# A change to a kernel

A Trainium2 kernel in raw Bass. Each change is traced through the code before it is run; then its result is given, and at the end why.

## The inputs

From the reference program:

~~~python
D_MODEL = 1024
BATCH = 1
SEQ = 1024
DEPTH = 1
PLE_DIM = 256
N_HEADS = 16
N_KV_HEADS = 2
HEAD_DIM = 64
GROUP = N_HEADS // N_KV_HEADS
ATTN_WIDTH = N_HEADS * HEAD_DIM
KV_WIDTH = N_KV_HEADS * HEAD_DIM
CONV_WIDTH = D_MODEL
CONV_KERNEL = 31
WINDOW = 128
BLOCK = 128
ROPE_DIM = HEAD_DIM // 4
ROPE_THETA = 500000.0
N_BRANCH = 2
EPS = 1e-6
MAX_POS_OFFSET = 1024
COL_SIZES = (CONV_WIDTH, CONV_WIDTH, CONV_WIDTH,
             ATTN_WIDTH, KV_WIDTH, KV_WIDTH, ATTN_WIDTH,
             D_MODEL, D_MODEL)
IN_WIDTH = sum(COL_SIZES)
kernel_name = "hybrid_conformer_conv_swa_sink_gated_merge"
_drawn_inputs = setup_inputs
def setup_inputs(seed: int = 0) -> dict:
    key = jax.random.key(seed)
    ks = jax.random.split(key, 20)
    f32 = jnp.float32
    x = jax.random.normal(ks[0], (BATCH, SEQ, D_MODEL), f32)
    p = jax.random.normal(ks[1], (DEPTH, BATCH, SEQ, PLE_DIM), f32)
    offsets = jax.random.randint(ks[2], (BATCH, 1), 0, MAX_POS_OFFSET, dtype=jnp.int32)
    positions = offsets + jnp.arange(SEQ, dtype=jnp.int32)[None, :]
    w_in = jax.random.normal(ks[3], (DEPTH, D_MODEL, IN_WIDTH), f32) * D_MODEL ** -0.5
    ln_pre = 1.0 + 0.05 * jax.random.normal(ks[4], (DEPTH, D_MODEL), f32)
    ln_post = 1.0 + 0.05 * jax.random.normal(ks[5], (DEPTH, D_MODEL), f32)
    w_dw = jax.random.normal(ks[6], (DEPTH, CONV_KERNEL, CONV_WIDTH), f32) * CONV_KERNEL ** -0.5
    b_dw = 0.02 * jax.random.normal(ks[7], (DEPTH, CONV_WIDTH), f32)
    conv_ln_g = 1.0 + 0.05 * jax.random.normal(ks[8], (DEPTH, CONV_WIDTH), f32)
    conv_ln_b = 0.02 * jax.random.normal(ks[9], (DEPTH, CONV_WIDTH), f32)
    w_pw = jax.random.normal(ks[10], (DEPTH, CONV_WIDTH, CONV_WIDTH), f32) * CONV_WIDTH ** -0.5
    sinks = 0.5 * jax.random.normal(ks[11], (DEPTH, N_HEADS), f32)
    w_br_conv = jax.random.normal(ks[12], (DEPTH, CONV_WIDTH, D_MODEL), f32) * CONV_WIDTH ** -0.5
    w_br_attn = jax.random.normal(ks[13], (DEPTH, ATTN_WIDTH, D_MODEL), f32) * ATTN_WIDTH ** -0.5
    w_out = jax.random.normal(ks[14], (DEPTH, D_MODEL, D_MODEL), f32) * D_MODEL ** -0.5
    w_ple_gate = jax.random.normal(ks[15], (DEPTH, D_MODEL, D_MODEL), f32) * D_MODEL ** -0.5
    w_ple_proj = jax.random.normal(ks[16], (DEPTH, PLE_DIM, D_MODEL), f32) * PLE_DIM ** -0.5
    return {"x": x, "p": p, "positions": positions, "w_in": w_in, "ln_pre": ln_pre,
            "ln_post": ln_post, "w_dw": w_dw, "b_dw": b_dw, "conv_ln_g": conv_ln_g,
            "conv_ln_b": conv_ln_b, "w_pw": w_pw, "sinks": sinks, "w_br_conv": w_br_conv,
            "w_br_attn": w_br_attn, "w_out": w_out, "w_ple_gate": w_ple_gate,
            "w_ple_proj": w_ple_proj}
def setup_inputs(seed=0):
    import zlib
    import numpy as np
    out = dict(_drawn_inputs(seed))
    spreads = {}
    factors = {'conv_ln_b': 4.323, 'sinks': 8.0}
    for name, (base, spread) in spreads.items():
        noise = np.random.default_rng([zlib.crc32(name.encode()), seed]).standard_normal(out[name].shape)
        drawn = base * np.exp(spread * noise) if base else spread * noise
        out[name] = __import__('jax').numpy.asarray(drawn.astype(out[name].dtype))
    for name, factor in factors.items():
        out[name] = (out[name] * factor).astype(out[name].dtype)
    return out
~~~

## The kernel

This version passes the check below. Parts that the changes do not touch are left out, as marked.

~~~python
from contextlib import ExitStack
import concourse.bass as bass
from concourse import mybir
F32 = mybir.dt.float32
F32R = mybir.dt.float32r
I32 = mybir.dt.int32
U32 = mybir.dt.uint32
ALU = mybir.AluOpType
ACT = mybir.ActivationFunctionType
AX_X = mybir.AxisListType.X
P = 128
D = 1024
S = 1024
KT = D // P
HALF = 512
# ... lines 16 to 18 left out
HEADS = 16
NB = S // P
HD = 64
EPS = 1e-6
SCALE = HD ** -0.5
NEG = -3.0e38
# ... lines 25 to 29 left out
C0 = 42
D0 = 50
# ... lines 32 to 38 left out
PLE_STEPS = 2
# ... lines 40 to 44 left out
def build(nc, dram):
    with ExitStack() as ctx:
        def sem(name):
            return ctx.enter_context(nc.semaphore(name))
        KB = 1024
        start = (nc.sbuf_base + 31) // 32 * 32
        RA, RB, RC, RD, RE = (start + 32 * KB * j for j in range(5))
        W = start + 160 * KB
        G = W + 24 * KB
        def at(name, shape, dt, offset):
            return nc.alloc_sbuf_tensor_at(name, [P] + shape, dt, offset=offset)
        h_hi = at("h_hi", [KT, S], F32R, RA)
        h_lo = at("h_lo", [KT, S], F32R, RB)
        ple_out = at("ple_out", [KT, S], F32, RB)
        conv = at("conv", [KT, S], F32, RC)
        qo = at("qo", [KT, S], F32, RD)
        p_raw = at("p_raw", [PLE_KT, S], F32, RD)
        p_hi = at("p_hi", [PLE_KT, S], F32R, RD + 8 * KB)
        p_lo = at("p_lo", [PLE_KT, S], F32R, RD + 16 * KB)
        u_size = (4 * (PAD + S) + 31) // 32 * 32
        u = [at(f"u{j}", [PAD + S], F32, RD + 32 * KB - u_size * (2 - j)) for j in range(2)]
        kdup = at("kdup", [2, S], F32, RE)
        vkeys = at("vkeys", [NB, P], F32, RE + 8 * KB)
        cos_t = at("cos_t", [S], F32, RE + 12 * KB)
        sin_t = at("sin_t", [S], F32, RE + 16 * KB)
# ... lines 70 to 80 stand in the diff
        c_hi = at("c_hi", [KT, S], F32R, RB)
        c_lo = at("c_lo", [KT, S], F32R, RC)
        y_hi = at("y_hi", [KT, S], F32R, RE)
        y_lo = at("y_lo", [KT, S], F32R, RD)
        m_hi = at("m_hi", [KT, S], F32R, RB)
        m_lo = at("m_lo", [KT, S], F32R, RA)
        wout = at("wout", [KT, S], F32, RC)
        x1_hi = at("x1_hi", [KT, S], F32R, RE)
# ... lines 89 to 91 left out
        w_hi = at("w_hi", [2, KT * P], F32R, W + 8 * KB)
        w_lo = at("w_lo", [2, KT * P], F32R, W + 16 * KB)
        tanh_t = at("tanh_t", [S], F32, G)
        diag = at("diag", [NB, P], F32, G)
        diag_ln = at("diag_ln", [NB, P], F32, G + 4 * KB)
        tanh_h = at("tanh_h", [HALF], F32, G + 2 * KB)
        ring_h = at("ring_h", [2, 2, HALF], F32, G + 4 * KB)
# ... lines 99 to 105 stand in the diff
        upper = at("upper", [P], F32, G + 21 * KB)
        upper_q = at("upper_q", [P], F32, G + 21 * KB + 512)
        cols = at("cols", [NCOL], F32, G + 22 * KB)
        small = G + 22 * KB + 4 * ((NCOL + 7) // 8 * 8)
        names = {}
        for name, n in (("half_g", KT), ("half_b", KT), ("mean_sq", 8), ("rstd", 8), ("expo", 8), ("sinks", 16),
                        ("smax", 16), ("nmax", 16), ("esink", 16), ("denom", 16), ("rden", 16)):
# ... lines 113 to 115 left out
        sinks, smax, nmax, esink, denom, rden = (names[n] for n in ("sinks", "smax", "nmax", "esink", "denom", "rden"))
        assert small <= nc.sbuf_usable_end
        psg = ctx.enter_context(nc.psum_tensor("psg", [P, 2, S], F32))
        psb = ctx.enter_context(nc.psum_tensor("psb", [P, 4, HALF], F32))
# ... lines 120 to 125 left out
        w_lo_ready = sem("w_lo_ready")
        tile_done = sem("tile_done")
        ps_free = [sem("ps_free0"), sem("ps_free1")]
        spilled = [sem("spilled0"), sem("spilled1")]
        ple_spilled = [sem(f"ple_spilled{k}") for k in range(KT)]
        gate_loaded = [sem("gate_loaded0"), sem("gate_loaded1")]
        tanh_ready = sem("tanh_ready")
# ... lines 133 to 149 left out
        bcast_done = sem("bcast_done")
        full_ready = sem("full_ready")
        hi_ready = sem("hi_ready")
        lo_ready = sem("lo_ready")
        conv_done = sem("conv_done")
# ... lines 155 to 162 stand in the diff
        rope_done = sem("rope_done")
        k_dup = sem("k_dup")
        v_turned = sem("v_turned")
        v_ready = sem("v_ready")
        scores_done = sem("scores_done")
        cur_copied = sem("cur_copied")
        prev_used = sem("prev_used")
        max_ready = sem("max_ready")
# ... lines 171 to 177 stand in the diff
        ln_tanh = sem("ln_tanh")
        ln_full = sem("ln_full")
        out_ready = sem("out_ready")
        stored = sem("stored")
        XT, PT, WALL, COLS, CONST, POS, SINKS, OUT = (dram[n] for n in (
# ... lines 183 to 190 stand in the diff
            def __init__(self, eng, s):
                self.eng, self.s, self.base, self.n = eng, s, 0, 0
            def step(self, ins):
                ins.then_inc(self.s, 1)
                self.n += 1
            def wait(self):
                self.eng.wait_ge(self.s, self.base + self.n)
            def enter(self, i, per, first=0):
                self.before, self.per = self.base + self.n, per
                self.base, self.n = (i - first) * per + self.before, 0
            def leave(self, times):
                assert self.n == self.per, (self.n, self.per)
                self.base, self.n = self.before + self.per * times, 0
# ... lines 204 to 209 left out
        def _(sp):
            def load_weights(step, slot, need=None):
                if need is not None:
                    sp.wait_ge(w_lo_ready, need)
                sp.dma_start(w_raw[:, slot, :], WALL[:, step, :]).then_inc(w_loaded[slot], 16)
# ... lines 215 to 222 left out
            sp.dma_start(ident[:], CONST[:, 0, :]).then_inc(consts_loaded, 16)
            sp.dma_start(cols[:], COLS).then_inc(consts_loaded, 16)
            sp.dma_start(upper[:], CONST[:, 1, :]).then_inc(consts_loaded, 16)
            sp.dma_start(upper_q[:], CONST[:, 2, :]).then_inc(consts_loaded, 16)
            sp.dma_start(sinks[:], SINKS).then_inc(consts_loaded, 16)
# ... lines 228 to 242 left out
        def _(pe):
            def product(slot, rhs_hi, rhs_lo, ready=None, kts=KT, wslot=0, wk=0, halves=(0, 1), beside=None):
                for k in range(kts):
# ... lines 246 to 250 left out
                    for n, (w, r) in enumerate(passes):
                        for h in halves:
                            mm = nc.tensor.matmul(psg[:, slot, h * HALF:(h + 1) * HALF],
# ... lines 254 to 257 left out
            def first_pair():
                order = [(0, 0)] + [(slot, k - slot) for k in range(1, KT - 2) for slot in range(2)]
                order += [(0, KT - 2), (0, KT - 1)] + [(1, k) for k in range(KT - 3, KT)]
                for slot, k in order:
# ... lines 262 to 266 left out
                    for n, (w, r) in enumerate(((w_hi, h_hi), (w_lo, h_hi), (w_hi, h_lo))):
                        for h in range(2):
                            mm = nc.tensor.matmul(psg[:, slot, h * HALF:(h + 1) * HALF], w[:, slot, k * P:(k + 1) * P],
# ... lines 270 to 273 left out
            def tile(a2, j, rhs_hi, rhs_lo, ready=None, halves=(0, 1), beside=None):
                pe.wait_ge(w_lo_ready, a2 * 2 + (j + PLE_STEPS + 1))
                pe.wait_ge(ps_free[j], a2 + 4)
                product(j, rhs_hi, rhs_lo, ready, wslot=j, halves=halves, beside=beside)
# ... lines 278 to 291 left out
            def mean_square(ready, count, blocks=range(NB)):
                pe.wait_ge(ready, count)
                for c in blocks:
                    mm = nc.tensor.matmul(psb[:, 2, c:c + 1], sums[:, c * P:(c + 1) * P], ones[:, 0:1],
                                          start=True, stop=True)
                mm.then_inc(msq_done, 1)
            def broadcast(n, banks=(0, 1), source=diag):
                pe.wait_ge(diag_ready, n)
                dg = source[:].rearrange("p c q -> p (c q)")
                for h, bank in enumerate(banks):
                    mm = nc.tensor.matmul(psb[:, bank, :], ones[:], dg[:, h * HALF:(h + 1) * HALF], start=True, stop=True)
                mm.then_inc(bcast_done, 1)
# ... lines 304 to 306 left out
            for t in range(KT):
                if t % 4 == 0:
                    pe.wait_ge(w_lo_ready, t // 4 + 1)
                if t >= 2:
                    pe.wait_ge(ps_free[t % 2], t // 2)
                product(t % 2, p_hi, p_lo, kts=PLE_KT, wslot=t // 4, wk=(t % 4) * PLE_KT,
                        beside=p_tile_ready if t == 0 else None)
# ... lines 314 to 318 left out
            pairs(A0 + 2, Q0, h_hi, h_lo)
            def turn_values(k):
                if k != 1:
                    return
                pe.wait_ge(ps_free[1], 4 + V_TILE // 2 + 1)
                for c in range(NB):
                    mm = nc.tensor.transpose(psb[:, 2 + c // 4, (c % 4) * P:(c % 4 + 1) * P], v_t[:, c * P:(c + 1) * P], ident[:])
                mm.then_inc(v_turned, 1)
# ... lines 327 to 416 stand in the diff
            tile(D0 // 2 + 3, 1, h_hi, h_lo, beside=lambda k: broadcast(2, source=diag_ln) if k == 1 else None)
            pairs(E0, F0, o_hi, o_lo, KT)
            pairs(F0, G0, c_hi, c_lo, 2 * KT)
            pairs(G0, H0, y_hi, y_lo, 3 * KT)
# ... lines 421 to 428 left out
        def _(pool):
            own = Chain(pool, pool_own)
            nc.gpsimd.memset(ones[:], 1.0).then_inc(init_done, 1)
            own.step(nc.gpsimd.memset(expo[:], -0.5))
            def rsqrt(n, c=slice(0, NB)):
                pool.wait_ge(msq_ready, n)
                own.wait()
# ... lines 436 to 440 left out
            own.wait()
            nc.gpsimd.tensor_scalar(cos_t[:], cos_t[:], -2.0, 1.0, ALU.mult, ALU.add).then_inc(trig_ready, 1)
            nc.gpsimd.tensor_scalar(sin_t[:], sin_t[:], cols[:, COL_SGN:COL_SGN + 1], None, ALU.mult).then_inc(trig_ready, 1)
# ... lines 444 to 449 left out
        def _(act):
            def settled():
                act.nop(nofuse=True)
            def high(a2, j):
                act.wait_ge(w_loaded[j % 2], (a2 + j // 2) * 16 + 32)
                act.wait_ge(tile_done, a2 * 2 + (j + KT - 1))
                nc.scalar.activation(w_hi[:, j % 2, :], w_raw[:, j % 2, :], ACT.Copy).then_inc(w_hi_ready, 1)
            def product_done(a2, j):
                act.wait_ge(tile_done, a2 * 2 + (j + KT + 1))
            def read_out(a2, j):
                act.wait_ge(ps_free[j], a2 + 5)
# ... lines 461 to 463 left out
            def spill(dst, slot):
                act.dma_start(dst, ring[:, slot, :]).then_inc(spilled[slot], 16)
# ... lines 466 to 518 left out
            def glu_and_merge(i, first=False):
# ... lines 520 to 522 left out
                nc.scalar.activation(tanh_t[:], psg[:, 0, :], ACT.Tanh, scale=0.5).then_inc(ps_free[0], 1)
# ... lines 524 to 526 left out
                if not first:
                    act.wait_ge(spilled[0], i * 16)
                nc.scalar.activation(ring[:, 0, :], psg[:, 0, :], ACT.Tanh, scale=0.5).then_inc(ps_free[0], 1)
                act.wait_ge(ps_free[0], i * 2 + 6)
# ... lines 531 to 533 left out
                if not first:
                    act.wait_ge(spilled[1], i * 16)
                nc.scalar.activation(ring[:, 1, :], psg[:, 1, :], ACT.Tanh, scale=0.5).then_inc(ps_free[1], 1)
                act.wait_ge(ps_free[1], i * 2 + 6)
# ... lines 538 to 542 left out
            nc.scalar.activation(v_t[:], cos_t[:], ACT.Sin, scale=0.5).then_inc(sin_ready, 1)
# ... lines 544 to 546 left out
            nc.scalar.activation(k_raw[:], psg[:, 0, :], ACT.Copy).then_inc(qk_raw, 1)
            high(K_TILE // 2, 2)
            product_done(K_TILE // 2, 1)
            act.wait_ge(trig_ready, 1)
            nc.scalar.activation(v_t[:], psg[:, 1, :], ACT.Copy).then_inc(ps_free[1], 1)
            def query_pair(i, conv_over=False):
                for j in range(2):
                    high(i + Q0 // 2, j + 1)
                    product_done(i + Q0 // 2, j)
                    if conv_over:
                        act.wait_ge(conv_done, KT + 1)
                    settled()
                    nc.scalar.activation(qo[:, i * 2 + j, :], psg[:, j, :], ACT.Copy).then_inc(qk_raw, 1)
            query_pair(0)
            act.wait_ge(rope_done, 1)
            for g in range(2):
                for half in range(2):
                    act.dma_start(kdup[half * HD:(half + 1) * HD, g, :], k_raw[g * HD:(g + 1) * HD, :]).then_inc(k_dup, 16)
            act.wait_ge(v_turned, 1)
            nc.scalar.activation(vkeys[:].rearrange("p c d -> p (c d)"), psb[:, 2:4, :].rearrange("p b s -> p (b s)"),
# ... lines 567 to 642 stand in the diff
                act.wait_ge(centred, c + 1)
                if c >= 2:
                    act.wait_ge(var_summed, c)
                nc.scalar.activation(ring[:, c % 2, :], conv[:, c, :], ACT.Square).then_inc(sq_made, 1)
            for m in range(KT):
                a2, j = (D0 + m) // 2, m % 2
                product_done(a2, j)
                act.wait_ge(full_ready, m + KT)
                nc.scalar.activation(tanh_t[:], psg[:, j, :], ACT.Tanh, scale=0.5).then_inc(tanh_ready, 1)
                high(a2, j + 2)
                act.wait_ge(full_ready, m + (KT + 1))
                split_high(o_hi, m, qo[:, m, :], 0.5)
# ... lines 655 to 657 left out
            def load_gate(r, slot, a2):
                act.wait_ge(ps_free[slot], a2 + 4)
                act.dma_start(ring[:, slot, :], GATES[:, r, :]).then_inc(gate_loaded[slot], 16)
            def norm_tanh(k):
# ... lines 662 to 664 left out
                nc.scalar.activation((tanh_t, work)[k % 2][:], conv[:, k, :], ACT.Tanh, bias=half_b[:, k:k + 1],
                                     scale=half_g[:, k:k + 1]).then_inc(ln_tanh, 1)
# ... lines 667 to 670 left out
            for m in range(KT):
                a2, j = (E0 + m) // 2, m % 2
                load_gate(m, j, a2)
                if m == 0:
                    act.wait_ge(tile_done, E0 + KT)
# ... lines 676 to 705 left out
            def w_out_tile(a2, j, m, h):
                half = slice(h * HALF, (h + 1) * HALF)
# ... lines 708 to 713 left out
            def x1_high(h, k):
                half = slice(h * HALF, (h + 1) * HALF)
# ... lines 716 to 719 left out
            def gate_tile(a2, j, m, h, more=True, again=True):
                half = slice(h * HALF, (h + 1) * HALF)
# ... lines 722 to 747 left out
        def _(dve):
            own = Chain(dve, vec)
            stt = nc.vector.scalar_tensor_tensor
            def product_done(a2, j):
                dve.wait_ge(tile_done, a2 * 2 + (j + KT + 1))
            def low(step, slot):
                dve.wait_ge(w_hi_ready, step + 1)
                nc.vector.tensor_tensor(w_lo[:, slot, :], w_raw[:, slot, :], w_hi[:, slot, :].bitcast(F32),
                                        ALU.subtract).then_inc(w_lo_ready, 1)
            def tile_low(t):
                low(t + PLE_STEPS, t % 2)
# ... lines 759 to 828 left out
            def conv_steps():
                for i in range(KT):
# ... lines 831 to 847 left out
                    own.wait()
                    nc.vector.tensor_tensor(acc, acc, work[:], ALU.add).then_inc(conv_done, 1)
# ... lines 850 to 861 left out
            def rope(t, slot, count, free):
                dve.wait_ge(qk_raw, count)
                dve.wait_ge(trig_ready, 2)
                dve.nop(nofuse=True)
                nc.vector.stream_shuffle(rtmp[:], psg[:, slot, :], swap).then_inc(ps_free[slot], 1)
                dve.wait_ge(ps_free[slot], free)
                own.step(nc.vector.tensor_tensor(rtmp[:], rtmp[:], sin_t[:], ALU.mult))
                own.step(nc.vector.tensor_tensor(t, t, cos_t[:], ALU.mult))
                own.wait()
                nc.vector.tensor_tensor(t, t, rtmp[:], ALU.add).then_inc(rope_done, 1)
            tile_low(Q0)
            taps(4)
            rope(k_raw[:], 0, 1, K_TILE // 2 + 5)
            for j in range(KT):
                tile_low(Q0 + 1 + j)
                taps(5 if j < 4 else 40)
                dve.wait_ge(rope_done, j + 1)
# ... lines 879 to 946 stand in the diff
            def add_to_variance(c):
                dve.wait_ge(sq_made, c + 1)
                dve.wait_ge(var_summed, c + 1)
                nc.vector.tensor_tensor(sums[:], sums[:], ring[:, c % 2, :], ALU.add).then_inc(var_summed, 1)
            own.wait()
            for m in range(KT):
# ... lines 953 to 959 stand in the diff
                nc.vector.tensor_tensor(qo[:, m, :], qo[:, m, :], work[:], ALU.mult).then_inc(full_ready, 1)
                if m < KT // 2:
                    centre(2 * m)
                    centre(2 * m + 1)
                split_low(o_lo, o_hi, m, qo[:, m, :], m + (KT + 1), 0.5)
# ... lines 965 to 969 left out
            def norm_scale(k):
                dve.wait_ge(bcast_done, 2)
                nc.vector.tensor_tensor(conv[:, k, :], conv[:, k, :], banks01, ALU.mult).then_inc(ln_scaled, 1)
            def norm_finish(k):
                dve.wait_ge(ln_tanh, k + 1)
                own.step(nc.vector.tensor_scalar(conv[:, k, :], conv[:, k, :], col("ln_g", k), col("ln_b", k), ALU.mult, ALU.add))
                own.wait()
                stt(conv[:, k, :], (tanh_t, work)[k % 2][:], 1.0, conv[:, k, :], ALU.add, ALU.mult).then_inc(ln_full, 1)
# ... lines 978 to 982 left out
            for m in range(KT):
# ... lines 984 to 994 left out
                stt(merged[:, m, :], ring[:, j, :], 1.0, psg[:, j, :], ALU.add, ALU.mult).then_inc(ps_free[j], 1)
                tile_low(E0 + m + 2)
            c_low(KT - 1)
            with dve.Fori(0, KT // 2) as i:
                for j in range(2):
# ... lines 1000 to 1002 left out
                    nc.vector.tensor_tensor(work[:], psg[:, j, :], ring[:, j, :], ALU.mult).then_inc(ps_free[j], 1)
# ... lines 1004 to 1017 left out
            def add_square(a2, j, m, h):
                half = slice(h * HALF, (h + 1) * HALF)
# ... lines 1020 to 1022 left out
            def x1_full(h, k):
                half = slice(h * HALF, (h + 1) * HALF)
# ... lines 1025 to 1029 left out
            def x1_low(h, k):
                half = slice(h * HALF, (h + 1) * HALF)
# ... lines 1032 to 1039 left out
            def gate_tile(a2, j, m, h):
                half = slice(h * HALF, (h + 1) * HALF)
# ... lines 1042 to 1074 left out
def kernel(x, p, positions, w_in, ln_pre, ln_post, w_dw, b_dw, conv_ln_g, conv_ln_b,
           w_pw, sinks, w_br_conv, w_br_attn, w_out, w_ple_gate, w_ple_proj):
# ... lines 1077 to 1084 left out
    first = np.stack([glu, val, gconv, gattn], axis=2).reshape(P, 4 * KT, KT * P)
    ple = k_major(np.asarray(w_ple_proj)[0]).reshape(P, PLE_STEPS, KT * P)
    weights = np.concatenate([ple, first, k, v, q, cgate, agate] +
                             [k_major(np.asarray(w)[0]) for w in (w_br_attn, w_pw, w_br_conv, w_out, w_ple_gate)], axis=1)
    per_tile = lambda a: np.asarray(a)[0].reshape(KT, P).T
    taps = np.asarray(w_dw)[0].reshape(TAPS, KT, P).transpose(2, 1, 0).reshape(P, KT * TAPS)
    dim = np.arange(P) % HD
    inv = np.where(dim < 16, (500000.0 ** (-(dim % 8) / 8.0)), 0.0).astype(np.float32)
    sgn = np.where(dim < 8, -1.0, 1.0).astype(np.float32)
    cols = np.concatenate([per_tile(a) for a in (ln_pre, ln_post, conv_ln_g, conv_ln_b, b_dw)] +
# ... lines 1095 to 1101 stand in the diff
        "weights": weights, "cols": cols, "masks": masks,
        "positions": np.broadcast_to(np.asarray(positions), (P, S)),
        "sinks_b": np.broadcast_to(np.asarray(sinks)[0][order], (P, HEADS)),
    }
    arrays = {n: np.ascontiguousarray(a) for n, a in arrays.items()}
# ... lines 1107 to 1115 left out
~~~

## The check

Each version is built for the chip and then run in the instruction-level simulator with its race detector on. The run must end, and the outputs must be finite and agree with the reference within bounds. A version can fail by a data race, a semaphore race, a deadlock, NaN or inf, wrong values, a read of memory that it has not written, or a refusal by the build. The simulator fills memory that was never written with NaN and refuses most reads of bytes that still belong to an earlier tile.

## Change 1, to the kernel above

~~~diff
--- before.py
+++ after.py
@@ -70,11 +70,10 @@
         rtmp = at("rtmp", [S], F32, RE + 20 * KB)
         v_t = at("v_t", [S], F32, RE + 24 * KB)
         k_raw = at("k_raw", [S], F32, RE + 28 * KB)
-        probs = at("probs", [HEADS, P], F32, RE + 12 * KB)
-        pt_cur = at("pt_cur", [2, HALF], F32, RE + 20 * KB)
-        pt_prev = at("pt_prev", [2, HALF], F32, RE + 24 * KB)
-        kblk = at("kblk", [2, 2 * P], F32, RE + 28 * KB)
-        vblk = at("vblk", [2, P], F32, RE + 30 * KB)
+        probs = [at(f"probs{g}", [HEADS // 2, P], F32, RE + KB * (24, 12)[g]) for g in range(2)]
+        pt_all = at("pt_all", [2, HALF], F32, RE + 16 * KB)
+        pt_prev = at("pt_prev", [2, HALF], F32, RE + 20 * KB)
+        vstep = at("vstep", [NB - 1, P], F32, RE + 28 * KB)
         o_hi = at("o_hi", [KT, S], F32R, RE)
         o_lo = at("o_lo", [KT, S], F32R, RD)
         merged = at("merged", [KT, S], F32, RA)
@@ -99,7 +98,6 @@
         ring = at("ring", [2, S], F32, G + 4 * KB)
         work = at("work", [S], F32, G + 12 * KB)
         square = at("square", [HALF], F32, G + 14 * KB)
-        q_blk = at("q_blk", [KT, P], F32, G + 12 * KB)
         sums = at("sums", [S], F32, G + 16 * KB)
         ident = at("ident", [P], F32, G + 20 * KB)
         ones = at("ones", [P], F32, G + 20 * KB + 512)
@@ -155,8 +153,9 @@
         csum_done = sem("csum_done")
         x_again = [sem("x_again0"), sem("x_again1")]
         ple_loaded = [sem("ple_loaded0"), sem("ple_loaded1")]
-        qk_ready = sem("qk_ready")
-        vb_ready = sem("vb_ready")
+        vstep_ready = sem("vstep_ready")
+        half_done = sem("half_done")
+        half_free = sem("half_free")
         mean_done = sem("mean_done")
         centred = sem("centred")
         qk_raw = sem("qk_raw")
@@ -171,7 +170,8 @@
         exp_done = sem("exp_done")
         probs_ready = sem("probs_ready")
         turned = sem("turned")
-        pt_ready = sem("pt_ready")
+        pt_masked = sem("pt_masked")
+        pt_copied = sem("pt_copied")
         pv_done = sem("pv_done")
         o_ready = sem("o_ready")
         ln_scaled = sem("ln_scaled")
@@ -183,8 +183,11 @@
             "xT", "pT", "weights", "cols", "masks", "positions", "sinks_b", "outT"))
         GATES, PLE = dram["gates"], dram["ple"]
         banks01 = psb[:, 0:2, :].rearrange("p b s -> p (b s)")
-        def score_banks(gp):
-            return psb[:, 2 * (gp % 2):2 * (gp % 2) + 2, :].rearrange("p b (h k) -> p (b h) k", h=2)
+        def score_banks(jp):
+            return psb[:, 2 * jp:2 * jp + 2, :].rearrange("p b (h k) -> p (b h) k", h=2)
+        turn_bank, out_bank = psg[:, 1, 0:HALF], psg[:, 1, HALF:S]
+        def four(g, jp):
+            return slice(8 * g + 4 * jp, 8 * g + 4 * jp + 4)
         def col(name, k):
             return cols[:, k + COL[name]:k + COL[name] + 1]
         class Chain:
@@ -327,90 +330,102 @@
             tile(Q0 // 2, 0, h_hi, h_lo)
             tile(Q0 // 2, 1, h_hi, h_lo, beside=turn_values)
             pairs(Q0 + 2, C0, h_hi, h_lo)
-            def block_stages(n, first=False):
-                def scores(g):
-                    if g == 0 or first:
-                        pe.wait_ge(qk_ready, n * 2 + (3 if g or not first else 2))
+            def scores(p, jp):
+                n, g = divmod(p, 2)
+                i = 2 * p + jp
+                if n == 0 and jp == 0:
+                    pe.wait_ge(rope_done, 5 + 4 * g)
+                    pe.wait_ge(k_dup, 64)
+                if i == 0:
+                    pe.wait_ge(v_ready, 1)
+                if i >= 2:
+                    pe.wait_ge(prev_used, i - 1)
+                for j2 in range(2):
                     for par in range(2):
-                        if g == 1:
-                            pe.wait_ge(prev_used, n * 4 + (par + 1))
-                        elif not first and par == 0:
-                            pe.wait_ge(pt_ready, n * 4)
-                        elif not first:
-                            pe.wait_ge(o_ready, n * 2)
-                        for j in range(4):
-                            rows = slice(par * HD, par * HD + HD)
-                            c = j % 2 * 2 * P
-                            rhs = kblk[rows, g, P:] if first else kblk[rows, g, :]
-                            mm = nc.tensor.matmul(psb[:, 2 * par + j // 2, c + (P if first else 0):c + 2 * P],
-                                                  q_blk[rows, 4 * g + j, :], rhs, start=True, stop=True)
-                            if j == 3:
-                                mm.then_inc(scores_done, 1)
-                def transposes(g):
-                    pe.wait_ge(probs_ready, n * 2 + (g + 1))
-                    if g == 0:
-                        pe.wait_ge(prev_used, n * 4 + 3)
-                    else:
-                        pe.wait_ge(pt_ready, n * 4 + 2)
-                    for gp in (2 * g, 2 * g + 1):
-                        for j in range(4):
-                            mm = nc.tensor.transpose(psb[:, gp % 2, j * P:(j + 1) * P], probs[:, 4 * gp + j, :], ident[:])
-                        mm.then_inc(turned, 1)
-                def outputs(g):
-                    pe.wait_ge(pt_ready, n * 4 + (2 * g + 2))
-                    if g == 0:
-                        pe.wait_ge(vb_ready, n + 1)
-                    pe.wait_ge(prev_used, n * 4 + 4)
-                    for part, pt in ((1, pt_cur), (0, pt_prev)):
-                        if first and part == 0:
-                            continue
-                        for par in range(2):
-                            mm = nc.tensor.matmul(psb[par * HD:(par + 1) * HD, 2 + g, :], vblk[:, part, g * HD:(g + 1) * HD],
-                                                  pt[:, par, :], start=(part == 1), stop=(part == 0 or first))
-                            if part == 0 or first:
-                                mm.then_inc(pv_done, 1)
-                return scores, transposes, outputs
-            def attention(n, slot, c2, second=False):
-                scores, _, _ = block_stages(n)
-                _, last_transposes, last_outputs = block_stages(n - 1, second)
-                def beside(k):
+                        rows = slice(par * HD, par * HD + HD)
+                        lo = P if n == 0 else 0
+                        mm = nc.tensor.matmul(psb[:, 2 * jp + par, j2 * 2 * P + lo:(j2 + 1) * 2 * P],
+                                              qo[rows, 4 * g + 2 * jp + j2, n * P:(n + 1) * P],
+                                              kdup[rows, g, n * P - P + lo:(n + 1) * P], start=True, stop=True)
+                mm.then_inc(scores_done, 1)
+            def turn(p, jp):
+                n, g = divmod(p, 2)
+                i = 2 * p + jp
+                pe.wait_ge(probs_ready, i + 1)
+                if i == 0:
+                    pe.wait_ge(ps_free[1], C0 // 2 + 4)
+                else:
+                    pe.wait_ge(pt_copied, i)
+                for h in range(4):
+                    mm = nc.tensor.transpose(turn_bank[:, h * P:(h + 1) * P], probs[g][:, 4 * jp + h, :], ident[:])
+                mm.then_inc(turned, 1)
+            def outputs(p, jp):
+                n, g = divmod(p, 2)
+                i = 2 * p + jp
+                pe.wait_ge(pt_copied, i + 1)
+                if n > 0:
+                    pe.wait_ge(pt_masked, i - 3)
+                    pe.wait_ge(vstep_ready, 1)
+                if jp == 0 and p > 0:
+                    pe.wait_ge(o_ready, p)
+                gs = slice(g * HD, (g + 1) * HD)
+                for par in range(2):
+                    mm = nc.tensor.matmul(out_bank[par * HD:(par + 1) * HD, jp * 2 * P:(jp + 1) * 2 * P], vkeys[:, n, gs],
+                                          pt_all[:, i % 2, par * 2 * P:(par + 1) * 2 * P], start=True, stop=(n == 0))
+                    if n == 0:
+                        mm.then_inc(pv_done, 1)
+                for par in range(2 if n > 0 else 0):
+                    nc.tensor.matmul(out_bank[par * HD:(par + 1) * HD, jp * 2 * P:(jp + 1) * 2 * P], vstep[:, n - 1, gs],
+                                     pt_prev[:, i % 2, par * 2 * P:(par + 1) * 2 * P], start=False,
+                                     stop=True).then_inc(pv_done, 1)
+            def attention(p):
+                n, h = divmod(p, 2)
+                t = C0 + n
+                half = slice(h * HALF, (h + 1) * HALF)
+                scores(p, 0)
+                if h == 0:
+                    pe.wait_ge(w_lo_ready, t + PLE_STEPS + 1)
+                if n == 0:
+                    pe.wait_ge(ps_free[0], C0 // 2 + 4)
+                elif h == 0:
+                    pe.wait_ge(half_free, n)
+                else:
+                    pe.wait_ge(ps_free[(t - 1) % 2], (t - 1) // 2 + 5)
+                for k in range(KT):
                     if k == 2:
-                        last_transposes(0)
-                    elif k == 4:
-                        last_outputs(0)
-                        last_transposes(1)
-                    elif k == 6:
-                        last_outputs(1)
-                        scores(0)
-                        scores(1)
-                tile(c2, slot, h_hi, h_lo, beside=beside)
-            scores, _, _ = block_stages(0, True)
-            pe.wait_ge(v_ready, 1)
-            scores(0)
-            tile(C0 // 2, 0, h_hi, h_lo, beside=lambda k: scores(1) if k == 6 else None)
-            attention(1, 1, C0 // 2, True)
-            with pe.Fori(1, NB // 2) as i:
-                attention(i * 2, 0, i + C0 // 2)
-                attention(i * 2 + 1, 1, i + C0 // 2)
-            _, last_transposes, last_outputs = block_stages(NB - 1)
+                        if p > 0:
+                            turn(p - 1, 0)
+                        scores(p, 1)
+                    elif k == 4 and p > 0:
+                        outputs(p - 1, 0)
+                        turn(p - 1, 1)
+                    elif k == 6 and p > 0:
+                        outputs(p - 1, 1)
+                    for m, (w, r) in enumerate(((w_hi, h_hi), (w_lo, h_hi), (w_hi, h_lo))):
+                        mm = nc.tensor.matmul(psg[:, 0, half], w[:, t % 2, k * P:(k + 1) * P], r[:, k, half],
+                                              start=(k == 0 and m == 0), stop=(k == KT - 1 and m == 2))
+                mm.then_inc((half_done, tile_done)[h], 1)
+            for p in range(2 * NB):
+                attention(p)
             def attention_end(k):
-                if k == 2:
-                    last_transposes(0)
+                if k == 1:
+                    turn(2 * NB - 1, 0)
+                elif k == 2:
+                    outputs(2 * NB - 1, 0)
+                    turn(2 * NB - 1, 1)
                 elif k == 4:
-                    last_outputs(0)
-                    last_transposes(1)
-                elif k == 6:
-                    last_outputs(1)
+                    outputs(2 * NB - 1, 1)
             def conv_mean(k):
                 if k != 1:
                     return
                 pe.wait_ge(csum_done, KT + 1)
-                pe.wait_ge(pt_ready, 4 * NB)
-                pe.wait_ge(o_ready, 2 * NB)
                 for h in range(2):
                     mm = nc.tensor.matmul(psb[:, h, :], ones[:], sums[:, h * HALF:(h + 1) * HALF], start=True, stop=True)
                 mm.then_inc(mean_done, 1)
+            pe.wait_ge(half_free, NB)
+            pe.wait_ge(ps_free[1], D0 // 2 + 4)
             tile(D0 // 2, 0, h_hi, h_lo, beside=attention_end)
+            pe.wait_ge(o_ready, 2 * NB)
             tile(D0 // 2, 1, h_hi, h_lo, beside=conv_mean)
             pairs(D0 + 2, D0 + 6, h_hi, h_lo)
             tile(D0 // 2 + 3, 0, h_hi, h_lo, beside=lambda k: mean_square(var_summed, KT + 1) if k == 1 else None)
@@ -567,76 +582,70 @@
                                  ACT.Copy).then_inc(v_ready, 1)
             query_pair(1)
             query_pair(2, True)
-            act.wait_ge(rope_done, 1 + KT // 2)
-            act.wait_ge(k_dup, 64)
-            nc.scalar.activation(q_blk[:, 0:KT // 2, :], qo[:, 0:KT // 2, 0:P], ACT.Copy).then_inc(qk_ready, 1)
-            nc.scalar.activation(kblk[:, :, P:], kdup[:, :, 0:P], ACT.Copy).then_inc(qk_ready, 1)
             query_pair(KT // 2 - 1)
-            act.wait_ge(rope_done, 1 + KT)
-            nc.scalar.activation(q_blk[:, KT // 2:, :], qo[:, KT // 2:, 0:P], ACT.Copy).then_inc(qk_ready, 1)
-            def load_qk(n):
-                settled()
-                nc.scalar.activation(q_blk[:], qo[:, :, bass.ds(n * P, P)], ACT.Copy).then_inc(qk_ready, 1)
-                settled()
-                nc.scalar.activation(kblk[:], kdup[:, :, bass.ds(n * P - P, 2 * P)], ACT.Copy).then_inc(qk_ready, 1)
-            def load_v(n, first=False):
-                if first:
-                    nc.scalar.activation(vblk[:, 1, :], vkeys[:, 0, :], ACT.Copy).then_inc(vb_ready, 1)
+            def copy_scores(p, jp):
+                n, g = divmod(p, 2)
+                i = 2 * p + jp
+                act.wait_ge(scores_done, i + 1)
+                if n > 0:
+                    act.wait_ge(turned, i - 3)
+                nc.scalar.activation(probs[g][:, 4 * jp:4 * jp + 4, :], score_banks(jp)[:, :, P:], ACT.Copy).then_inc(cur_copied, 1)
+            def copy_turned(p, jp):
+                i = 2 * p + jp
+                act.wait_ge(turned, i + 1)
+                if i >= 2:
+                    act.wait_ge(pv_done, 2 * (i - 1))
+                nc.scalar.activation(pt_all[:, i % 2, :], turn_bank, ACT.Copy).then_inc(pt_copied, 1)
+            def exps(p):
+                g = p % 2
+                act.wait_ge(max_ready, p + 1)
+                for h in range(8):
+                    head = slice(8 * g + h, 8 * g + h + 1)
+                    nc.scalar.activation(probs[g][:, h, :], probs[g][:, h, :], ACT.Exp, bias=nmax[:, head], scale=SCALE,
+                                         accum_out=denom[:, head])
+                g8 = slice(8 * g, 8 * g + 8)
+                nc.scalar.activation(esink[:, g8], esink[:, g8], ACT.Exp).then_inc(exp_done, 1)
+            def copy_outputs(p):
+                n, g = divmod(p, 2)
+                act.wait_ge(pv_done, 4 * (p + 1))
+                nc.scalar.activation(qo[:, 4 * g:4 * g + 4, n * P:(n + 1) * P],
+                                     out_bank.rearrange("p (m q) -> p m q", m=4), ACT.Copy).then_inc(o_ready, 1)
+            def gate_half(p):
+                n, h = divmod(p, 2)
+                half = slice(h * HALF, (h + 1) * HALF)
+                if h == 0:
+                    act.wait_ge(half_done, n + 1)
+                    if n > 0:
+                        act.wait_ge(half_free, n)
                 else:
-                    settled()
-                    nc.scalar.activation(vblk[:], vkeys[:, bass.ds(n - 1, 2), :], ACT.Copy).then_inc(vb_ready, 1)
-            act.wait_ge(v_ready, 1)
-            load_v(0, True)
-            def attention(n, first, last, c2, slot):
-                def copy_scores(gp):
-                    act.wait_ge(scores_done, n * 4 + (gp + 1))
-                    nc.scalar.activation(probs[:, 4 * gp:4 * gp + 4, :], score_banks(gp)[:, :, P:], ACT.Copy).then_inc(cur_copied, 1)
-                def exps(gp):
-                    for h in range(4 * gp, 4 * gp + 4):
-                        nc.scalar.activation(probs[:, h, :], probs[:, h, :], ACT.Exp, bias=nmax[:, h:h + 1], scale=SCALE,
-                                             accum_out=denom[:, h:h + 1])
-                    if gp % 2 == 1:
-                        g8 = slice(4 * gp - 4, 4 * gp + 4)
-                        nc.scalar.activation(esink[:, g8], esink[:, g8], ACT.Exp).then_inc(exp_done, 1)
-                def outputs(g):
-                    act.wait_ge(pv_done, n * 4 + (2 * g + 2))
-                    settled()
-                    nc.scalar.activation(qo[:, 4 * g:4 * g + 4, bass.ds(n * P, P)],
-                                         psb[:, 2 + g, :].rearrange("p (m q) -> p m q", m=4), ACT.Copy).then_inc(o_ready, 1)
-                if not first:
-                    act.wait_ge(turned, n * 4)
-                copy_scores(0)
-                copy_scores(1)
-                copy_scores(2)
-                act.wait_ge(max_ready, n * 2 + 1)
-                exps(0)
-                copy_scores(3)
-                exps(1)
-                act.wait_ge(max_ready, n * 2 + 2)
-                exps(2)
-                exps(3)
-                product_done(c2, slot)
-                if not first:
-                    act.wait_ge(ps_free[1 - slot], c2 + 4 + slot)
-                nc.scalar.activation(tanh_t[:], psg[:, slot, :], ACT.Tanh, scale=0.5).then_inc(tanh_ready, 1)
-                high(c2, slot + 2)
-                if not last:
-                    load_qk(n + 1)
-                outputs(0)
-                outputs(1)
-                if not last:
-                    load_v(n + 1)
-                read_out(c2, slot)
-                spill(GATES[:, n + KT, :], slot)
-            c2 = C0 // 2
-            high(c2, 1)
-            attention(0, True, False, c2, 0)
-            attention(1, False, False, c2, 1)
-            with act.Fori(1, NB // 2 - 1) as i:
-                attention(i * 2, False, False, i + c2, 0)
-                attention(i * 2 + 1, False, False, i + c2, 1)
-            attention(NB - 2, False, False, c2 + NB // 2 - 1, 0)
-            attention(NB - 1, False, True, c2 + NB // 2 - 1, 1)
+                    product_done((C0 + n) // 2, n % 2)
+                    if n > 0:
+                        act.wait_ge(ps_free[(n - 1) % 2], (C0 + n - 1) // 2 + 5)
+                nc.scalar.activation(tanh_t[:, half], psg[:, 0, half], ACT.Tanh, scale=0.5).then_inc(tanh_ready, 1)
+                if h == 1:
+                    high((C0 + n) // 2, n % 2 + 2)
+            def spill_gate(n):
+                read_out((C0 + n) // 2, n % 2)
+                spill(GATES[:, n + KT, :], n % 2)
+            high(C0 // 2, 1)
+            for p in range(2 * NB):
+                copy_scores(p, 0)
+                if p > 0:
+                    gate_half(p - 1)
+                    copy_turned(p - 1, 0)
+                copy_scores(p, 1)
+                if p > 0:
+                    copy_turned(p - 1, 1)
+                exps(p)
+                if p > 0:
+                    copy_outputs(p - 1)
+                if p > 0 and p % 2 == 0:
+                    spill_gate(p // 2 - 1)
+            gate_half(2 * NB - 1)
+            copy_turned(2 * NB - 1, 0)
+            copy_turned(2 * NB - 1, 1)
+            copy_outputs(2 * NB - 1)
+            spill_gate(NB - 1)
             act.wait_ge(spilled[0], 16 * 12)
             act.wait_ge(spilled[1], 16 * 12)
             def square_conv(c):
@@ -879,68 +888,78 @@
                 rope(qo[:, j, :], j % 2, j + 2, (Q0 + j) // 2 + 5)
             def heads(ap, n):
                 return ap.rearrange("p (a q) -> p a q", a=1).to_broadcast([P, n, P])
-            def attention(n, first, c2, slot):
-                def maxima(gp):
-                    hs = slice(4 * gp, 4 * gp + 4)
-                    dve.wait_ge(cur_copied, n * 4 + (gp + 1))
-                    if first:
-                        stt(probs[:, hs, :], heads(upper_q[:], 4), NEG, probs[:, hs, :], ALU.mult, ALU.add).then_inc(prev_used, 1)
-                    else:
-                        dve.nop(nofuse=True)
-                        nc.vector.copy_predicated(probs[:, hs, :], heads(upper_q[:].bitcast(U32), 4),
-                                                  score_banks(gp)[:, :, 0:P]).then_inc(prev_used, 1)
-                    dve.wait_ge(prev_used, n * 4 + (gp + 1))
-                    own.step(nc.vector.tensor_reduce(smax[:, hs], probs[:, hs, :], AX_X, ALU.max))
-                    if gp % 2 == 1:
-                        g8 = slice(8 * (gp // 2), 8 * (gp // 2) + 8)
-                        own.wait()
-                        own.step(stt(smax[:, g8], smax[:, g8], SCALE, sinks[:, g8], ALU.mult, ALU.max))
-                        own.wait()
-                        own.step(nc.vector.tensor_scalar(nmax[:, g8], smax[:, g8], -1.0, None, ALU.mult))
-                        own.wait()
-                        nc.vector.tensor_tensor(esink[:, g8], sinks[:, g8], smax[:, g8], ALU.subtract).then_inc(max_ready, 1)
-                def normalise(g):
-                    g8 = slice(8 * g, 8 * g + 8)
-                    dve.wait_ge(exp_done, n * 2 + (g + 1))
-                    own.step(nc.vector.tensor_tensor(denom[:, g8], denom[:, g8], esink[:, g8], ALU.add))
-                    own.wait()
-                    own.step(nc.vector.reciprocal(rden[:, g8], denom[:, g8]))
-                    own.wait()
-                    nc.vector.tensor_tensor(probs[:, g8, :], probs[:, g8, :],
-                                            rden[:, g8].rearrange("p (h a) -> p h a", a=1).to_broadcast([P, 8, P]),
+            def maxima(p, jp):
+                n, g = divmod(p, 2)
+                i = 2 * p + jp
+                hs = four(g, jp)
+                four_probs = probs[g][:, 4 * jp:4 * jp + 4, :]
+                dve.wait_ge(cur_copied, i + 1)
+                if n == 0:
+                    stt(four_probs, heads(upper_q[:], 4), NEG, four_probs, ALU.mult, ALU.add).then_inc(prev_used, 1)
+                else:
+                    nc.vector.copy_predicated(four_probs, heads(upper_q[:].bitcast(U32), 4),
+                                              score_banks(jp)[:, :, 0:P]).then_inc(prev_used, 1)
+                dve.wait_ge(prev_used, i + 1)
+                own.step(nc.vector.tensor_reduce(smax[:, hs], four_probs, AX_X, ALU.max))
+            def with_sinks(p):
+                g8 = slice(8 * (p % 2), 8 * (p % 2) + 8)
+                own.wait()
+                own.step(stt(smax[:, g8], smax[:, g8], SCALE, sinks[:, g8], ALU.mult, ALU.max))
+                own.wait()
+                own.step(nc.vector.tensor_scalar(nmax[:, g8], smax[:, g8], -1.0, None, ALU.mult))
+                own.wait()
+                nc.vector.tensor_tensor(esink[:, g8], sinks[:, g8], smax[:, g8], ALU.subtract).then_inc(max_ready, 1)
+            def normalise(p):
+                g = p % 2
+                g8 = slice(8 * g, 8 * g + 8)
+                dve.wait_ge(exp_done, p + 1)
+                own.step(nc.vector.tensor_tensor(denom[:, g8], denom[:, g8], esink[:, g8], ALU.add))
+                own.wait()
+                own.step(nc.vector.reciprocal(rden[:, g8], denom[:, g8]))
+                own.wait()
+                for jp in range(2):
+                    hs = four(g, jp)
+                    four_probs = probs[g][:, 4 * jp:4 * jp + 4, :]
+                    nc.vector.tensor_tensor(four_probs, four_probs,
+                                            rden[:, hs].rearrange("p (h a) -> p h a", a=1).to_broadcast([P, 4, P]),
                                             ALU.mult).then_inc(probs_ready, 1)
-                def split_window(g):
-                    for gp in (2 * g, 2 * g + 1):
-                        dve.wait_ge(turned, n * 4 + (gp + 1))
-                        if g == 1 or not first:
-                            dve.wait_ge(pv_done, n * 4 + 2 * g)
-                        ps = psb[:, gp % 2, :].rearrange("p (j q) -> p j q", j=4)
-                        prev = pt_prev[:, gp % 2, :].rearrange("p (j q) -> p j q", j=4)
-                        cur = pt_cur[:, gp % 2, :].rearrange("p (j q) -> p j q", j=4)
-                        own.step(nc.vector.tensor_tensor(prev, ps, heads(upper[:], 4), ALU.mult))
-                        own.wait()
-                        nc.vector.tensor_tensor(cur, ps, prev, ALU.subtract).then_inc(pt_ready, 1)
-                maxima(0)
-                maxima(1)
-                maxima(2)
-                maxima(3)
-                normalise(0)
-                split_window(0)
-                normalise(1)
-                dve.wait_ge(tanh_ready, n + 1)
-                dve.wait_ge(spilled[slot], (c2 - C0 // 2) * 16 + 16 * 8)
-                stt(ring[:, slot, :], tanh_t[:], 1.0, psg[:, slot, :], ALU.add, ALU.mult).then_inc(ps_free[slot], 1)
-                low(c2 * 2 + (slot + 2 + PLE_STEPS), slot)
-                split_window(1)
-            c2 = C0 // 2
+            def mask_turned(p, jp):
+                i = 2 * p + jp
+                if p < 2:
+                    return
+                dve.wait_ge(pt_copied, i + 1)
+                dve.wait_ge(pv_done, 2 * (i - 1))
+                nc.vector.tensor_tensor(pt_prev[:, i % 2, :].rearrange("p (h q) -> p h q", h=4),
+                                        pt_all[:, i % 2, :].rearrange("p (h q) -> p h q", h=4), heads(upper[:], 4),
+                                        ALU.mult).then_inc(pt_masked, 1)
+            def gate_half(p):
+                n, h = divmod(p, 2)
+                half = slice(h * HALF, (h + 1) * HALF)
+                dve.wait_ge(tanh_ready, p + 1)
+                dve.wait_ge(spilled[n % 2], (n // 2) * 16 + 16 * 8)
+                stt(ring[:, n % 2, half], tanh_t[:, half], 1.0, psg[:, 0, half], ALU.add, ALU.mult).then_inc(
+                    (half_free, ps_free[n % 2])[h], 1)
+                if h == 1:
+                    tile_low(C0 + n + 2)
             tile_low(C0 + 1)
-            attention(0, True, c2, 0)
-            attention(1, False, c2, 1)
-            with dve.Fori(1, NB // 2) as i:
-                own.enter(i, 2 * 16, 1)
-                attention(i * 2, False, i + c2, 0)
-                attention(i * 2 + 1, False, i + c2, 1)
-            own.leave(NB // 2 - 1)
+            dve.wait_ge(v_ready, 1)
+            dve.wait_ge(k_dup, 64)
+            nc.vector.tensor_tensor(vstep[:], vkeys[:, 0:NB - 1, :], vkeys[:, 1:NB, :], ALU.subtract).then_inc(vstep_ready, 1)
+            for p in range(2 * NB):
+                if p > 0:
+                    normalise(p - 1)
+                maxima(p, 0)
+                if p > 0:
+                    mask_turned(p - 1, 0)
+                maxima(p, 1)
+                with_sinks(p)
+                if p > 0:
+                    mask_turned(p - 1, 1)
+                    gate_half(p - 1)
+            normalise(2 * NB - 1)
+            gate_half(2 * NB - 1)
+            mask_turned(2 * NB - 1, 0)
+            mask_turned(2 * NB - 1, 1)
             def centre(c):
                 dve.wait_ge(mean_done, 1)
                 stt(conv[:, c, :], banks01, -1.0 / D, conv[:, c, :], ALU.mult, ALU.add).then_inc(centred, 1)
@@ -953,7 +972,7 @@
                 a2, j = (D0 + m) // 2, m % 2
                 if m == 6:
                     variance(2)
-                dve.wait_ge(tanh_ready, m + (KT + 1))
+                dve.wait_ge(tanh_ready, m + (2 * KT + 1))
                 stt(work[:], tanh_t[:], 1.0, psg[:, j, :], ALU.add, ALU.mult).then_inc(ps_free[j], 1)
                 tile_low(D0 + m + 2)
                 dve.wait_ge(ps_free[j], a2 + 5)
@@ -1095,7 +1114,7 @@
                           [taps, inv[:, None], sgn[:, None]], axis=1)
     part, free = np.arange(P)[:, None], np.arange(P)[None, :]
     masks = np.stack([part == free, part > free, free > part], axis=1).astype(np.float32)
-    order = [2 * (4 * g + j) + par for g in range(2) for par in range(2) for j in range(4)]
+    order = [2 * (4 * g + 2 * jp + j2) + par for g in range(2) for jp in range(2) for par in range(2) for j2 in range(2)]
     arrays = {
         "xT": np.asarray(x)[0].T.reshape(KT, P, S).transpose(1, 0, 2),
         "pT": np.asarray(p)[0, 0].T.reshape(PLE_KT, P, S).transpose(1, 0, 2),
~~~

### Trace

1. The hunks in order.
 - Buffers: `probs` splits into `probs0` (RE+24K, 4 KiB) and `probs1` (RE+12K, 4 KiB). `pt_all` is at RE+16K and `pt_prev` at RE+20K. `vstep` (7×512 B = 3.5 KiB) is at RE+28K. `kblk`, `vblk`, `pt_cur` and `q_blk` go.
 - Semaphores: `vstep_ready`, `half_done`, `half_free`, `pt_masked` and `pt_copied` arrive; `qk_ready`, `vb_ready` and `pt_ready` go.
 - Views: `score_banks(jp)` is psb banks 2jp and 2jp+1. `turn_bank` and `out_bank` are the two banks of psg slot 1.
 - PE: 16 unrolled trips, each half a gate tile in psg slot 0, with `scores`, `turn` and `outputs` placed between its matmuls.
 - ACT and DVE: the matching unrolled loops.
 - The `tanh_ready` offset becomes 2·KT+1, and the host `order` of the sinks changes.

2. Do the new buffers land on live data?
 - `probs0` covers `v_t`. Its last reader is `turn_values`, and ACT has passed `act.wait_ge(v_turned, 1)`.
 - `probs1` covers `cos_t`. `copy_scores(1,0)` waits `scores_done` 3, which follows PE's `rope_done` 5+4 = 9, the last rope.
 - `pt_all` covers `sin_t`. Its first write waits `turned` 1, which PE issues after that same `rope_done` 9.
 - `pt_prev` covers `rtmp`, written later by DVE behind `pt_copied`.
 - `vstep` covers `k_raw`. DVE did that rope itself and waits `k_dup` 64, the full count of four DMAs. It ends at 31.5 KiB, inside RE.

3. Is the arithmetic the same?
 - A score group is stored as (bank=par, j2), so h = 2·par+j2. Its head is 2(4g+2jp+j2)+par, exactly the new `order`; `four(g,jp)` indexes it as 8g+4jp+h.
 - `turn_bank` column block h lands in `pt_all`, and `par*2*P` selects j2 = 0, 1.
 - The output column is jp·256+j2·128, so m = 2jp+j2, the `qo` chunk order in `copy_outputs`.
 - For n>0 the result is V[n]·all + (V[n−1]−V[n])·prev. `vstep[n-1]` is `vkeys` n−1 minus n, and `upper` (part > free after turning) selects key > query, the previous block.
 - For n=0, NEG drives those probabilities to zero and `vstep` is skipped. Values agree.

4. Are the unwritten score columns read? With n=0 only columns P: of each 2P group are written. `copy_scores` reads `[:, :, P:]` and `maxima` takes the `stt` branch, so nothing else is read. From n=1, `lo` is 0 and 256 columns are written.

5. Accumulation bits and array tiles.
 - In `outputs`, par 0 writes partitions 0–63 and par 1 writes 64–127, which are different quadrants. Both starts precede both `start=False` matmuls; par 1's start falls between par 0's start and its accumulate, but in other quadrants, whose bits are the only ones it clears.
 - The jp=1 start clears the bits of jp=0's columns after those are complete. The Trainium skill's PSUM page says only bits are cleared and data stays.
 - In `scores`, the two 64-row tiles go to different banks (2jp and 2jp+1), so the row-tile collision that page warns of does not arise.

6. Reuse of psg slot 0.
 - n=0 waits `ps_free[0]` 21+4 = 25.
 - n=1, h=0 waits `half_free` 1. h=1 has t=43 and waits `ps_free[0]` 26, which `gate_half(1)` supplies.
 - n=7, h=1 has t=49 and waits `ps_free[0]` 24+5 = 29, supplied by n=6.
 - ACT's tanh and DVE's read follow one another through `tanh_ready` p+1. PE is then on the other half, another bank.
 - `tanh_t` halves are rewritten only after `half_free` n, or `ps_free` of tile n−1.

7. Slot 1 as attention banks.
 - `turn(0,0)` waits `ps_free[1]` 25; the last rope on slot 1 leaves (34+7)//2+5 = 25. Later turns wait `pt_copied` i.
 - `outputs(p,0)` waits `o_ready` p.
 - At the end, tile D0+1 waits `o_ready` 16. `copy_outputs(15)` follows both last `copy_turned` calls, so both banks are free.

8. Scores and transposed buffers.
 - `scores` i waits `prev_used` i−1, which is the maxima of i−2 on the same banks; DVE itself waited `cur_copied`.
 - `copy_scores` i=4 waits `turned` 1, the turn that read those four heads.
 - `copy_turned` i waits `pv_done` 2(i−1), meaning `outputs` i−2 finished. Does DVE's mask still read that slot? Those outputs waited `pt_masked` (i−2)−3, so the mask is done. The first mask is i=4, count 1, which matches `i - 3`.
 - `pt_prev` is guarded by the same `pv_done`.

9. Direct reads of `qo` by PE. `copy_outputs(p)` overwrites block n of group g after `pv_done` 4(p+1), which follows both `scores(p,·)` in PE order. Scores of p+1 read the other group or another block.

10. Softmax statistics.
 - `normalise(p)` waits `exp_done` p+1 and gives two `probs_ready`; `turn` waits i+1.
 - `nmax` and `esink` are rewritten two trips later, after that wait. `denom` is rewritten by ACT only after `max_ready` p+3, which follows `normalise(p)`.
 - `exp_done` sits on the ninth ACT instruction; the skill calls that queue strict FIFO, which is issue order. The eight exps and the `esink` exp are the same nine instructions as before, without the `copy_scores(3)` that stood among those of group 0.

11. Deadlock, a middle trip (p=6).
 - PE: `scores(6,0)`, then `half_free` 3 from DVE trip 5, then `turn(5,0)` needing `normalise(5)`, which follows `exps(5)` of ACT trip 5.
 - ACT: `copy_scores(6,0)`, `gate_half(5)` (tile done at the end of PE trip 5), `copy_turned(5,0)`, `copy_scores(6,1)` after PE's k=2 scores, then `copy_turned(5,1)`.
 - PE `outputs(5,0)` needs the mask after `maxima(6,0)`, already fed by ACT's first copy. `outputs(5,1)` needs the mask after `maxima(6,1)`, fed by k=2.
 - First trip: nothing but scores and the tile. Last: before tile D0, PE waits `half_free` 8 and `ps_free[1]` 29. DVE reaches `gate_half(15)` after `normalise(15)`, whose `exps(15)` needs no further PE work. No cycle.

12. Weights and spills.
 - `high` for tile C0+n+2 waits `tile_done` C0+n+9, the end of tile C0+n; `tile_done` still counts once a tile.
 - `ring` waits for n=2 are `spilled[0]` 144, nine spills, the ninth from `spill_gate(0)`. Totals stay 12 per slot.
 - The spill reads both halves but waits only the second half's `ps_free`. The first half's `stt` precedes it on DVE, and between them trip 2n+2 waits on `own` counts of later DVE instructions. This leans on DVE finishing in order; a residual doubt.

13. Handover. `tanh_ready` is now 16 after attention, so m+17 is right. `o_hi` overwrites RE only after tile D0's `tile_done`, behind `outputs(15,1)` at k=4. `conv_mean` reuses psb 0–1; the dropped waits are covered by `probs_ready` 32, which follows the last maxima. Other uses of `tanh_ready` or removed names in left-out lines cannot be checked.

14. Operands. PE takes F32 on both sides with bases 0 or 64; `mask_turned` inputs all start at partition 0. The `dve.nop` before `copy_predicated` is gone, but its `cur_copied` wait stays and now has a constant count. What that nop guarded is not printed.

15. Weighing: no fault on any schedule traced. The riskiest new access is ACT overwriting `pt_all` while the DVE mask may read it; `pe.wait_ge(pt_masked, i - 3)` with `act.wait_ge(pv_done, 2 * (i - 1))` closes it. The remaining doubts are the removed nop and the two-half spill. The forecast is a pass.

Verdict before the run: it passes the check (chance of passing: 83 in 100).

### Result

The version passed the check. It also gave the right result on a Trainium2 chip.

## Why change 1 passed

A near version failed with a data race:

~~~text
PsumBankConflict: PSUM bank conflict (core 0): DVE READ(psg) and the earlier Activation READ(psg) both use PSUM bank 2, partitions 0-31, and nothing orders them: the earlier instruction is Activation instruction #183 and engine DVE is only synchronized with Activation instructions through #181.
Prior Instruction I-3363 : ACT Activation wait:S[pv_done]>=6 out=[dt.float32@pt_all_68_set:[[1024, 128], [1, 512]]] in=[dt.float32@psg_set+1024:[[2048, 128], [1, 512]], 0, 1, 0] func=ActivationFunctionType.Copy  update:S[pt_copied]++1
[cut]
~~~

From that version to this one:

~~~diff
--- before.py
+++ after.py
@@ -357,6 +357,4 @@
                 else:
                     pe.wait_ge(pt_copied, i)
-                if i > 4:
-                    pe.wait_ge(pt_masked, i - 4)
                 for h in range(4):
                     mm = nc.tensor.transpose(turn_bank[:, h * P:(h + 1) * P], probs[g][:, 4 * jp + h, :], ident[:])
@@ -930,8 +928,8 @@
                 if p < 2:
                     return
-                dve.wait_ge(turned, i + 1)
+                dve.wait_ge(pt_copied, i + 1)
                 dve.wait_ge(pv_done, 2 * (i - 1))
                 nc.vector.tensor_tensor(pt_prev[:, i % 2, :].rearrange("p (h q) -> p h q", h=4),
-                                        turn_bank.rearrange("p (h q) -> p h q", h=4), heads(upper[:], 4),
+                                        pt_all[:, i % 2, :].rearrange("p (h q) -> p h q", h=4), heads(upper[:], 4),
                                         ALU.mult).then_inc(pt_masked, 1)
             def gate_half(p):
@@ -960,7 +958,7 @@
                     gate_half(p - 1)
             normalise(2 * NB - 1)
+            gate_half(2 * NB - 1)
             mask_turned(2 * NB - 1, 0)
             mask_turned(2 * NB - 1, 1)
-            gate_half(2 * NB - 1)
             def centre(c):
                 dve.wait_ge(mean_done, 1)
~~~

The weakest place is the single PSUM bank `turn_bank` (`psg[:, 1, 0:HALF]`). PE writes the transposes into it, ACT's `copy_turned` evacuates it, and DVE needs the same values for the masked copy. Here DVE never touches the bank: `mask_turned` reads `pt_all[:, i % 2, :]` in SBUF after `dve.wait_ge(pt_copied, i + 1)`. PE's next transposes wait `pt_copied` i, so the bank passes only between PE and ACT.

In the near version DVE read `turn_bank` itself after `dve.wait_ge(turned, i + 1)`. That wait orders it after PE, not after ACT's copy, which waits on the same `turned`. The message names this: a DVE READ of psg against the Activation copy to `pt_all`, whose wait `pv_done>=6` makes it i=4, the first group that is masked. Both are reads. The rule is on the PSUM skill page: two engines on one bank and quadrant at once collide, reads against reads included.

Moving the read to `pt_all` needs its own guard against overwriting. The mask of i comes before `outputs` of i through `pt_masked` i−3, and `copy_turned` of i+2 waits `pv_done` 2(i+1), which those outputs raise.

The trace in hindsight. Steps 7 and 8 decided it: `turn_bank` is handed over by `pt_copied`, and the mask's `pt_all` slot by `pt_masked` and `pv_done`. Step 15 named that slot as the riskiest access. It did not say why the mask reads SBUF instead of the bank, which is the near version's fault.

Step 7's "Later turns wait `pt_copied` i" and step 8's "The first mask is i=4, count 1" recount correctly. One sentence of step 12 is false: the two-half spill does not lean on DVE finishing in order.

The first half's `stt` raises `half_free` to n+1. PE waits that count before it issues `turn(2n+1, 0)`, and ACT waits for that turn in `copy_turned` before `spill_gate(n)`, so semaphores order the spill after both halves. Step 14 left the removed nop as a doubt. The pass shows the race detector accepts its removal, and the chip gave the right result; neither explains what the nop guarded. Step 13 left uses in left-out lines unchecked.

To carry over. When two engines consume one PSUM bank, check that something orders their reads against each other, not only each after the producer; if one reads an SBUF copy instead, check what holds back that copy's next overwrite.
